# A change to a kernel

A Trainium2 kernel in Tile for eight cores. Each change is traced through the code before it is run; then its result is given, and at the end why.

## The inputs

From the reference program:

~~~python
D_MODEL = 2048
BATCH = 1
SEQ = 512
DEPTH = 1
D_MIX = D_MODEL
D_LRU = D_MIX // 2
D_RWKV = D_MIX - D_LRU
LRU_HEADS = 4
LRU_BLOCK = D_LRU // LRU_HEADS
LRU_CONV = 4
LRU_C = 8.0
RWKV_HEAD = 64
RWKV_HEADS = D_RWKV // RWKV_HEAD
LORA_W = 64
LORA_A = 64
LORA_V = 32
LORA_G = 160
N_SHIFT = 3 * D_RWKV + LORA_W + LORA_A + LORA_G
D_IN = 2 * D_LRU + N_SHIFT
D_FF = 3 * D_MODEL
FFN_CONV = 3
D_PLE = 256
RMS_EPS = 1e-6
LNX_EPS = 64e-5
kernel_name = 'hybrid_rglru_rwkv7_parallel_heads'
~~~

The reference program's inputs, by name, type and shape, before any split over the cores:

~~~text
x: bfloat16 [1, 512, 2048]
p: bfloat16 [1, 1, 512, 256]
ln_mix: bfloat16 [1, 2048]
w_in: bfloat16 [1, 2048, 5408]
w_in_vres: bfloat16 [0, 2048, 32]
mu_shift: bfloat16 [1, 3360]
mu_shift_vres: bfloat16 [0, 32]
conv_a_w: bfloat16 [1, 4, 1024]
conv_a_b: bfloat16 [1, 1024]
lru_wx: bfloat16 [1, 4, 256, 256]
lru_bx: bfloat16 [1, 1024]
lru_wa: bfloat16 [1, 4, 256, 256]
lru_ba: bfloat16 [1, 1024]
lru_lambda: bfloat16 [1, 1024]
lru_norm: bfloat16 [1, 1024]
rwkv_w0: bfloat16 [1, 1024]
rwkv_w2: bfloat16 [1, 64, 1024]
rwkv_a0: bfloat16 [1, 1024]
rwkv_a2: bfloat16 [1, 64, 1024]
rwkv_v0: bfloat16 [0, 1024]
rwkv_v2: bfloat16 [0, 32, 1024]
rwkv_g2: bfloat16 [1, 160, 1024]
rwkv_kk: bfloat16 [1, 1024]
rwkv_ka: bfloat16 [1, 1024]
rwkv_rk: bfloat16 [1, 16, 64]
rwkv_lnx_w: bfloat16 [1, 1024]
rwkv_lnx_b: bfloat16 [1, 1024]
w_o: bfloat16 [1, 2048, 2048]
ln_ffn: bfloat16 [1, 2048]
w_gate: bfloat16 [1, 2048, 6144]
w_up: bfloat16 [1, 2048, 6144]
conv_f_w: bfloat16 [1, 3, 6144]
conv_f_b: bfloat16 [1, 6144]
w_down: bfloat16 [1, 6144, 2048]
ln_ple: bfloat16 [1, 2048]
w_ple_gate: bfloat16 [1, 2048, 2048]
w_ple_proj: bfloat16 [1, 256, 2048]
ln_ple_post: bfloat16 [1, 2048]
ln_final: bfloat16 [2048]
~~~

## The kernel

This version passes the check below. Parts that the changes do not touch are left out, as marked.

~~~python
from contextlib import ExitStack
import concourse.bass as bass
from concourse import mybir
F32 = mybir.dt.float32
F32R = mybir.dt.float32r
F16 = mybir.dt.float16
BF = mybir.dt.bfloat16
I32 = mybir.dt.int32
ALU = mybir.AluOpType
ACT = mybir.ActivationFunctionType
X = mybir.AxisListType.X
ALL8 = ("core_a", "core_b", "hbm")
GROUPS = [list(range(8))]
S = 512
TN = 256
NH = S // TN
NJ = TN // 128
C = 64
SA = 2.0 ** -3
SB = 2.0 ** -4
SF = 2.0 ** -5
SP = 2.0 ** -10
EM = 0.6065306597126334
def input_shard_spec():
    v = (None, ALL8)
    spec = {k: v for k in ("lru_lambda", "lru_norm", "lru_bx", "lru_ba", "rwkv_w0", "rwkv_a0", "rwkv_kk",
                           "rwkv_ka", "rwkv_lnx_w", "rwkv_lnx_b", "ln_ffn", "ln_ple", "ln_ple_post", "conv_f_b")}
    spec["ln_final"] = (ALL8,)
    spec["rwkv_rk"] = (None, ALL8, None)
    for k in ("rwkv_w2", "rwkv_a2", "rwkv_g2", "w_o", "w_gate", "w_up", "w_down", "w_ple_gate", "w_ple_proj", "conv_f_w"):
        spec[k] = (None, None, ALL8)
    spec["lru_wx"] = (None, ("core_a", "core_b"), None, "hbm")
    spec["lru_wa"] = (None, ("core_a", "core_b"), None, "hbm")
    return spec
def kernel(tc, ins, outs):
    nc = tc.nc
    out = outs[0]
    V, A, G, PE = nc.vector, nc.scalar, nc.gpsimd, nc.tensor
    def act(o, i, f, **kw):
        return A.activation(o, i, f, **kw)
    def tt(o, a, b, op, eng=None):
        return (eng or V).tensor_tensor(out=o, in0=a, in1=b, op=op)
    def ts(o, a, s1, s2, op0, op1, eng=None):
        return (eng or V).tensor_scalar(out=o, in0=a, scalar1=s1, scalar2=s2, op0=op0, op1=op1)
    def stt(o, a, s, b, op0, op1):
        return V.scalar_tensor_tensor(out=o, in0=a, scalar=s, in1=b, op0=op0, op1=op1)
    MUL, ADD, SUB, MAX = ALU.mult, ALU.add, ALU.subtract, ALU.max
    with tc.sbuf_pool(name="cst", bufs=1) as cst, tc.sbuf_pool(name="wts", bufs=1) as wts, \
            tc.sbuf_pool(name="hb", bufs=1) as hb, tc.sbuf_pool(name="sml", bufs=2) as sml, \
            tc.psum_pool(name="pz0", bufs=1) as pz0, tc.psum_pool(name="pz1", bufs=1) as pz1, tc.psum_pool(name="pwk0", bufs=2) as pwk0, \
            tc.psum_pool(name="pwk1", bufs=2) as pwk1, tc.psum_pool(name="psm0", bufs=1) as psm0, \
            tc.psum_pool(name="psm1", bufs=1) as psm1, ExitStack() as es:
        pwk, psm, pz = (pwk0, pwk1), (psm0, psm1), (pz0, pz1)
        half = [0]
        nmm = [0]
        def ps_mm():
            nmm[0] += 1
            if nmm[0] % 2:
                return pz[nmm[0] // 2 % 2].tile([128, 2, TN], F32, name="mm")
            return pwk[half[0]].tile([128, 2, TN], F32, name="wk")
        def ps_z():
            return pz[half[0]].tile([128, 2, TN], F32, name="mm")
        def ps_wk(shape=(128, 512), dt=F32):
            return pwk[half[0]].tile(list(shape), dt, name="wk")
        def ps_sm(shape, dt=F32):
            return psm[half[0]].tile(shape, dt, name="sm")
        tmo = es.enter_context(tc.sbuf_pool(name="tmo", bufs=1))
        stage1 = ExitStack()
        wt1 = stage1.enter_context(tc.sbuf_pool(name="wt1", bufs=1))
        lrp = stage1.enter_context(tc.sbuf_pool(name="lrp", bufs=1))
# ... lines 71 to 77 left out
        warm = cst.tile([1, 2], F32, name="warm")
        V.memset(warm[:], 0.0)
        act(warm[:, 0:1], warm[:, 1:2], ACT.Exp)
        idf = cst.tile([128, 128], F32, name="idf")
        G.memset(idf[:], 1.0)
        G.affine_select(out=idf[:], in_=idf[:], pattern=[[-1, 128]], compare_op=ALU.is_equal, fill=0.0, base=0, channel_multiplier=1)
        idb = cst.tile([128, 128], BF, name="idb")
        V.tensor_copy(idb[:], idf[:])
        win = ins["w_in"][0].rearrange("(k p) n -> p k n", p=128)
        tab = cst.tile([1, 8], F32, name="tab")
        V.memset(tab[:], 1.0)
        V.memset(tab[:, 0:1], 0.0)
        pmask = cst.tile([65, 1], F32, name="pmask")
        V.memset(pmask[:], 1.0)
        xo65 = wt1.tile([128, 2048], BF, name="xp")[0:65, :]
# ... lines 93 to 95 left out
        rowA = cst.tile([32, 128], BF, name="rowA")
# ... lines 97 to 100 left out
        rowB = cst.tile([32, 128], BF, name="rowB")
        rowC = cst.tile([32, 128], BF, name="rowC")
        V.memset(rowB[:], 0.0)
        nrow = [0]
        col = {}
        def addrows(name, n, ap, row, eng):
            r = nrow[0]
            eng.dma_start(row[r % 32:r % 32 + n, 0:ap.shape[-1]], ap)
            col[name] = r
            nrow[0] += n
        names = ("mu_rkv", "mu_l0", "mu_l2", "cw0", "cw1", "cb0", "cb1")
        for nm, n in zip(names, (3, 2, 1, 4, 4, 1, 1)):
            col[nm] = nrow[0]
            nrow[0] += n
        for i, nm in enumerate(("rwkv_w0", "rwkv_a0", "rwkv_kk", "rwkv_ka", "lru_bx", "lru_ba", "lru_lambda", "lru_norm")):
# ... lines 116 to 132 left out
        w_l = wt1.tile([128, 16, 384], BF, name="w3")[:, :, 0:288]
        w_z = {}
        zoff = {"k": sown + 3072, "r": sown + 2048, "v": sown + 4096, "xo": sown, "xn": soth, "y": sown + 1024}
        for nm in ("k", "r", "v"):
            w_z[nm] = wt1.tile([128, 16, 128], BF, name="w_" + nm)[:]
        w2 = wts.tile([128, 128], BF, name="w2")
        g2 = wts.tile([128, 2, 128], BF, name="g2")
        lwx = wts.tile([128, 2, 128], BF, name="lwx")
        lwa = wts.tile([128, 2, 128], BF, name="lwa")
        sbit = (spid % 2) * 128
        nbit = (1 - (spid % 2)) * 128
        def gate(dst, src):
            V.tensor_copy(dst, src)
        def load_z(nm):
            nc.sync.dma_start(w_z[nm], win[:, :, bass.ds(zoff[nm], 128)])
        def load_w(stage, src=None):
# ... lines 149 to 161 left out
            else:
                w3 = wt1.tile([128, 16, 384], BF, name="w3")
# ... lines 164 to 176 left out
        idr = cst.tile([128, 128], F32R, name="idr")
        V.tensor_copy(idr[:], idf[:])
        id64 = cst.tile([128, 64], F32, name="id64")
        tt(id64[:], idf[:, 0:64], idf[:, 64:128], ADD)
        id16 = cst.tile([128, 128], F16, name="id16")
        V.tensor_copy(id16[:], idf[:])
        up = cst.tile([128, 128], F16, name="up")
        G.memset(up[:], 1.0)
        G.affine_select(out=up[:], in_=up[:], pattern=[[1, 128]], compare_op=ALU.is_gt, fill=0.0, base=0, channel_multiplier=-1)
        def block_mask(b):
            n = 128 // b
            t = cst.tile([128, 128], F16, name=f"bm{b}")
            G.memset(t[:], 1.0)
            v3 = t[:].rearrange("p (n b) -> p n b", b=b)
            G.affine_select(out=v3, in_=v3, pattern=[[-b, n], [0, b]], compare_op=ALU.is_ge, fill=0.0, base=0, channel_multiplier=1)
            G.affine_select(out=v3, in_=v3, pattern=[[b, n], [0, b]], compare_op=ALU.is_ge, fill=0.0, base=b - 1, channel_multiplier=-1)
            return t
        bm16, bm64 = block_mask(16), block_mask(64)
        gm = cst.tile([128, 4, 128], F16, name="gm")
# ... lines 196 to 200 left out
        off16 = cst.tile([128, 128], F16, name="off16")
        tt(off16[:], bm64[:], bm16[:], SUB)
        bdf = cst.tile([128, 128], F32R, name="bdf")
        V.tensor_copy(bdf[:], bm64[:])
        ones = cst.tile([128, 128], F32, name="ones")
        V.memset(ones[:], 1.0)
        oneb = cst.tile([128, 1], BF, name="oneb")
        V.memset(oneb[:], 1.0)
        smask = cst.tile([128, TN], F32, name="smask")
        V.memset(smask[:], 1.0)
        V.memset(smask[:].rearrange("p (n c) -> p n c", c=C)[:, :, 0:1], 0.0)
        pA = ps_sm([128, 32], BF)
        PE.transpose(pA[:], rowA[:], idb[0:32, 0:32])
        gmix = cst.tile([128, 32], F32, name="gmix")
        V.tensor_copy(gmix[:], pA[:])
        omul = cst.tile([128, 3], F32, name="omul")
        ts(omul[:], gmix[:, 16:19], -1.0, 1.0, MUL, ADD)
        pc = cst.tile([128, 64], F32, name="pc")
        def P(name, i=0):
            r = col[name] + i
            return pc[:, r:r + 1]
        def rsqrt_small(o, x, n, nm, pre=None):
            y = sml.tile([128, n], F32, name=nm + "y")
            t = sml.tile([128, n], F32, name=nm + "t")
            ts(y[:].bitcast(I32), x.bitcast(I32), -0.5, 1597463007.0, MUL, ADD)
            for it in range(2):
                tt(t[:], y[:], y[:], MUL)
                stt(t[:], t[:], -0.5, x, MUL, MUL)
                stt(o if it == 1 else y[:], t[:], 1.5, y[:], ADD, MUL)
        def gather(name, dst, src, pattern):
            with tc.collective(replica_groups=GROUPS, shared_outs=[dst], sems=1) as cc:
                inc = cc.remote_dma_broadcast_einops(dst, src, remote_sem=cc.sems[0], repeat=pattern)
                cc.wait_inc(cc.sems[0], inc, acquire=[dst])
        def gather2(dst, src, sdst, ssrc):
            with tc.collective(replica_groups=GROUPS, shared_outs=[dst, sdst], sems=2) as cc:
                i2 = cc.remote_dma_broadcast_einops(sdst, ssrc, remote_sem=cc.sems[1], repeat="R p f -> S (R p) f")
                i1 = cc.remote_dma_broadcast_einops(dst, src, remote_sem=cc.sems[0], repeat="R p f -> S p R f")
                cc.wait_inc(cc.sems[1], i2, acquire=[sdst])
                cc.wait_inc(cc.sems[0], i1, acquire=[dst])
        ss65 = cst.tile([65, 1], F32, name="ss65")
        rs65 = cst.tile([128, 1], F32, name="rs65")
        v65 = cst.tile([128, 1], F32, name="v65")
        V.memset(v65[:], 1.0)
        j65 = tm1.tile([128, 4, 4, 128], F16, name="gmat")[:].rearrange("p a b n -> p (a b n)")
        ss65b = cst.tile([65, 1], F32, name="ss65b")
        act(j65[0:65, 0:1152], xo65[:, 0:1152], ACT.Square, accum_out=ss65[:])
        V.scalar_tensor_tensor(out=j65[0:65, 1152:2048], in0=xo65[:, 1152:2048], scalar=1.0, in1=xo65[:, 1152:2048],
                               op0=MUL, op1=MUL, accum_out=ss65b[:])
        tt(ss65[:], ss65[:], ss65b[:], ADD)
        ts(v65[0:65, :], ss65[:], 1.0 / 2048, 1e-6, MUL, ADD)
        rsqrt_small(rs65[:], v65[:], 1, "rx")
        tt(rs65[0:65, :], rs65[0:65, :], pmask[:], MUL)
        dg65 = cst.tile([65, 65], F16, name="dg65")
        ts(dg65[:], idf[0:65, 0:65], rs65[0:65, :], None, MUL, ALU.bypass)
        uTo = big.tile([128, 65, 16], F16, name="uTo")
        for kb, kn in ((0, 7), (7, 7), (14, 2)):
            p = ps_mm()
            p3 = p[:].rearrange("p a n -> p (a n)")[:, 0:kn * 65].rearrange("p (k n) -> p k n", k=kn)
            for k in range(kn):
                PE.matmul(p3[:, k, :], lhsT=xo65[:, (kb + k) * 128:(kb + k + 1) * 128], rhs=dg65[:], start=True, stop=True)
            tt(uTo[:].rearrange("p n k -> p k n")[:, kb:kb + kn, :], p3, gmix[:, kb:kb + kn].unsqueeze(2).to_broadcast([128, kn, 65]), MUL)
        uT = wt1.tile([128, 8, 64, 16], F16, name="uT")
        lz = wt1.tile([128, 8, 192], F16, name="lz")
        uTv, uTs = uT[:].rearrange("p r n k -> p r (n k)"), uTo[:, 1:65, :].rearrange("p n k -> p (n k)")
        with tc.collective(replica_groups=GROUPS, shared_outs=[uTv, lz[:]], sems=2) as cc:
            i1 = cc.remote_dma_broadcast_einops(uTv, uTs, remote_sem=cc.sems[0], repeat="R p f -> S p R f")
            lsrc = big.tile([128, 3, 64], F16, name="lsrc")
            V.memset(lsrc[:], 0.0)
            lsh = big.tile([128, 3, 64], F32, name="lsh")
# ... lines 270 to 293 left out
        dcw = wt1.tile([128, 8, 128], BF, name="dcw")
        for i in range(8):
            ts(dcw[:, i, :], idb[:], P(f"cw{i // 4}", i % 4), None, MUL, ALU.bypass)
        NDER = [0]
        der = cst.tile([128, 32], F32, name="der")
        def D(n=1):
            r = NDER[0]
            NDER[0] += n
            return der[:, r:r + n]
# ... lines 303 to 306 left out
        for o, nm in ((hbx, "lru_bx"), (hba, "lru_ba"), (hw0, "rwkv_w0"), (ha0, "rwkv_a0")):
# ... lines 308 to 314 left out
        gffn, gple = D(2), D(2)
# ... lines 316 to 333 left out
        xp = wt1.tile([128, 2048], BF, name="xp")
        xown, pin = (xp[:, i * 1024:(i + 1) * 1024].rearrange("p (t n) -> p t n", t=4) for i in range(2))
# ... lines 336 to 340 left out
        w_o = wts.tile([128, 16, 256], BF, name="w_o")
        gate(w_o[0:1, 0, 0:1], lz[0:1, 0, 0:1])
        nc.sync.dma_start(w_o[:], ins["w_o"][0].rearrange("(k p) n -> p k n", p=128))
        for nm in ("ln_ffn", "ln_ple", "ln_ple_post"):
# ... lines 345 to 348 left out
        zlast = hb.tile([128, 6], F32, name="zlast")
        xprev = hb.tile([128, 2, 3], F16, name="xprev")
        hlast = hb.tile([128, 1], F32, name="hlast")
        V.memset(hlast[:], 0.0)
        gprev = hb.tile([128, 6, 2], F32, name="gprev")
        V.memset(gprev[:], 0.0)
        s16 = [hb.tile([128, 64], F16, name=f"s16_{i}") for i in range(S // C + 1)]
        V.memset(s16[0][:], 0.0)
        xT = hb.tile([128, 2, S], BF, name="xT")
        h1 = hb.tile([128, 2, S], F32, name="h1")
        def stat_row(sqs, nm):
            p = ps_sm([1, TN])
            for i, q in enumerate(sqs):
                PE.matmul(p[:], lhsT=oneb[:], rhs=q, start=i == 0, stop=i == len(sqs) - 1)
            return p
        def bcast_rstd(st8, div, eps, scale, nm):
            p = ps_sm([128, NJ])
            for j in range(NJ):
                PE.matmul(p[:, j:j + 1], lhsT=st8[:, j * 128:(j + 1) * 128], rhs=ones[0:8, 0:1], start=True, stop=True)
            v = sml.tile([128, NJ], F32, name="bv")
            ts(v[:], p[:], 1.0 / div, eps, MUL, ADD)
            r = sml.tile([128, NJ], F32, name="br")
            rsqrt_small(r[:], v[:], NJ, "b")
            if scale != 1.0:
                ts(r[:], r[:], scale, None, MUL, ALU.bypass)
            return bcast_cols(r, nm)
        def bcast_cols(r, nm):
            rx = cur[0].tile([128, NJ, 128], F32R, name="rx")
            V.tensor_copy(rx[:], r[:].unsqueeze(2).to_broadcast([128, NJ, 128]))
            p = ps_sm([128, TN])
            for j in range(NJ):
                PE.matmul(p[:, j * 128:(j + 1) * 128], lhsT=rx[:, j, :], rhs=idr[:], start=True, stop=True)
            o = cur[0].tile([128, TN], F32, name="rb", bufs=3)
            A.copy(o[:], p[:])
            return o
        cur = [None]
        zpp = [None]
        def zproj(w, hf, first):
            if first:
                zpp[0] = ps_z()
            o = zpp[0][:, 0 if first else 1, :]
            for k in range(16):
                PE.matmul(o.rearrange("p (r n) -> p r n", r=4), lhsT=w[:, k, :], rhs=uT[:, 4 * hf:4 * hf + 4, :, k],
                          start=k == 0, stop=k == 15)
            return o
        def shifted(i, p, hf, o, m=128):
            a = hf * TN
            mui = pc[0:m, col["mu_rkv"] + i:col["mu_rkv"] + i + 1]
            t = TS()
            act(t[0:m, :], p, ACT.Copy, scale=omu[0:m, i:i + 1])
            stt(o[:, 1:TN], p[:, 0:TN - 1], mui, t[0:m, 1:TN], MUL, ADD)
            if hf == 0:
                V.tensor_copy(o[:, 0:1], t[0:m, 0:1])
                V.tensor_copy(zlast[0:m, i:i + 1], p[:, TN - 1:TN])
            else:
                stt(o[:, 0:1], zlast[0:m, i:i + 1], mui, t[0:m, 0:1], MUL, ADD)
        def T32(nm):
            return cur[0].tile([128, TN], F32, name=nm)
        def TL():
            return lrp.tile([128, TN], F32, name="ringl", bufs=6)
        def TS():
            return cur[0].tile([128, TN], F32, name="ring", bufs=5)
        def mixer(hf):
            a = hf * TN
            tmp = cur[0]
            half[0] = hf
            kz, rz, vz = T32("kz"), T32("rz"), T32("vz")
            zk = zproj(w_z["k"], hf, True)
            zr = zproj(w_z["r"], hf, False)
            shifted(1, zk, hf, kz[:])
            kkr = TS()
            ts(kkr[:], kz[:], P("rwkv_kk"), None, MUL, ALU.bypass)
            sq = TS()[:].bitcast(F32R)
            act(sq, kkr[:], ACT.Square)
            p = ps_sm([128, NJ, 2])
            for j in range(NJ):
                PE.matmul(p[:, j, :], lhsT=sq[:, j * 128:(j + 1) * 128], rhs=bdf[:].rearrange("p (h n) -> p h n", h=2)[:, :, 0],
                          start=True, stop=True)
            ssk = sml.tile([128, NJ * 2], F32, name="ssk")
            ts(ssk[:], p[:].rearrange("p j h -> p (j h)"), 1e-24, None, MAX, ALU.bypass)
            rk = sml.tile([128, NJ, 2], F32, name="rkk")
            rsqrt_small(rk[:].rearrange("p j h -> p (j h)"), ssk[:], NJ * 2, "rk")
            p = ps_sm([128, TN])
            rkx = TS()[:].bitcast(F32R)
            V.tensor_copy(rkx.rearrange("p (q n) -> p q n", q=NJ * 2),
                          rk[:].rearrange("p j h -> p (j h)").unsqueeze(2).to_broadcast([128, NJ * 2, 64]))
            for j in range(NJ):
                PE.matmul(p[:, j * 128:(j + 1) * 128], lhsT=rkx[:, j * 128:(j + 1) * 128], rhs=idr[:],
                          start=True, stop=True)
            kk = T32("kk")
            tt(kk[:], kkr[:], p[:], MUL)
            shifted(0, zr, hf, rz[:])
# ... lines 441 to 455 left out
            L = TS()
# ... lines 457 to 459 left out
            E = tmp.tile([128, nchunk, C + 1], F32, name="Ep")
# ... lines 461 to 463 left out
            idE = tmp.tile([128, nchunk, 64], F32, name="idE")
            tt(idE[:], id64[:].unsqueeze(1).to_broadcast([128, nchunk, 64]), E[:, :, C:C + 1].to_broadcast([128, nchunk, 64]), MUL, G)
            mt16 = tmp.tile([128, nchunk, 128], F16, name="mt16")
            G.memset(mt16[:], 0.0)
            En = T32("En")
            act(En[:], L[:], ACT.Exp, scale=-1.0)
            kmf = TS()
            act(kmf[:], ta[:], ACT.Identity, scale=hka, bias=oka)
            km = T32("km")
            tt(km[:], kmf[:], kz[:], MUL)
            zv = zproj(w_z["v"], hf, True)
            zxo = zproj(w_z["xo"], hf, False)
            shifted(2, zv, hf, vz[:])
            rkb = tmp.tile([128, TN], F16, name="rkb")
            stt(rkb[:], rz[:], P("rk"), km[:], MUL, MUL)
            p = ps_sm([128, TN])
            PE.matmul(p[:], lhsT=bm64[:], rhs=rkb[:], start=True, stop=True)
            bv = T32("bonv")
            tt(bv[:], vz[:], p[:], MUL)
            aq = tmp.tile([128, NJ, 2, 128], F32R, name="aq")
            ca = lambda i: aq[:, :, i, :].rearrange("p j (e c) -> p j e c", c=C)
# ... lines 485 to 487 left out
            bt = tmp.tile([128, TN], F32R, name="bt")
            kt = tmp.tile([128, TN], F32R, name="kt")
# ... lines 490 to 494 left out
            ch = tmp.tile([128, 4, TN], F16, name="ch")
# ... lines 496 to 503 left out
            tok = tmp.tile([128, 4, NJ, 128], F16, name="tok")
            A.copy(tok[:], ptk[:])
            btok, ktok, atok, vtok = (tok[:, i] for i in range(4))
            NB = NJ * 2
            gmat = tmp.tile([128, NB, 4, 128], F16, name="gmat")
# ... lines 509 to 517 left out
            am = tmp.tile([128, NB, 128], F16, name="am")
# ... lines 519 to 523 left out
            def W4(nm):
                return tmp.tile([128, NB, 128], F16, name="w4", bufs=8)
# ... lines 526 to 531 left out
            def mm4(l, r):
                p = ps_wk()
                for q in range(NB):
                    PE.matmul(p[:, q * 128:(q + 1) * 128], lhsT=l[:, q, :], rhs=r[:, q, :], start=True, stop=True)
                return p[:].rearrange("p (q n) -> p q n", q=NB)
            def cp(p):
                o = W4("cp")
                A.copy(o[:], p)
                return o
            def addto(p, x):
                o = W4("ad")
                tt(o[:], p, x[:], ADD)
                return o
# ... lines 545 to 555 left out
            rt = tmp.tile([128, NB, 2, 64], F16, name="rt")
# ... lines 557 to 566 left out
            wu = tmp.tile([128, NJ, 2, 128], F16, name="wu")
            tt(wu[:].rearrange("p j w (h n) -> p j h w n", h=2), p.rearrange("p (j h) (w n) -> p j h w n", j=NJ, w=2),
               x1[:].rearrange("p (j h) (w n) -> p j h w n", j=NJ, w=2), ADD)
            qh = tmp.tile([128, TN], F16, name="rkb")[:].rearrange("p (j n) -> p j n", j=NJ)
# ... lines 571 to 586 left out
            nn = tmp.tile([128, NJ, 2, 64], F32, name="nn")
# ... lines 588 to 600 left out
            for cI in range(nchunk):
# ... lines 602 to 606 left out
                for h in range(2):
                    hs = slice(64 * h, 64 * h + 64)
                    PE.matmul(py[h][64 * cc:64 * cc + 64, j, :], lhsT=qh[hs, j, 64 * cc:64 * cc + 64], rhs=s16[gI][hs, :],
                              start=False, stop=True, skip_group_check=True)
            yn = tmp.tile([128, NJ, 2, 64], F16, name="yn")
            mv = sml.tile([128, NJ, 2, 2], F32, name="mv")
            for j in range(NJ):
                for h in range(2):
                    bs = sml.tile([128, 6], F32, name="bs")
                    V.bn_stats(out=bs[:], in_=py[h][:, j, :])
                    V.bn_aggr(out=mv[:, j, h, :], in_=bs[:])
            va = sml.tile([128, NJ * 2], F32, name="va")
            ts(va[:], mv[:, :, :, 1].rearrange("p j h -> p (j h)"), 64e-5, None, ADD, ALU.bypass)
            rv = sml.tile([128, NJ * 2], F32, name="rv")
            rsqrt_small(rv[:], va[:], NJ * 2, "ln")
            for j in range(NJ):
                for h in range(2):
                    ts(yn[:, j, h, :], py[h][:, j, :], mv[:, j, h, 0:1], rv[:, 2 * j + h:2 * j + h + 1], SUB, MUL)
            p = ps_sm([128, NJ, 128], F16)
            for j in range(NJ):
                PE.transpose(p[:, j, :], yn[:, j].rearrange("p h n -> p (h n)"), id16[:])
            yt = TS()
            act(yt[:], p[:].rearrange("p j n -> p (j n)"), ACT.Identity, scale=P("lnx_w"), bias=P("lnx_b"))
            tt(yt[:], yt[:], bv[:], ADD)
            pay = tmp.tile([128, 2, TN], F16, name="pay1")
            tt(pay[:, 1, :], yt[:], gg[:], MUL)
            zx = lrp.tile([128, 2, 3 + TN], F16, name="zx")
# ... lines 634 to 641 left out
            yz = lrp.tile([128, TN], F32, name="yz")
# ... lines 643 to 645 left out
            xb16 = lrp.tile([128, 2, TN], F16, name="xb16")
# ... lines 647 to 658 left out
            act(tga[:], p[:, 1, :], ACT.Tanh, scale=0.5, bias=hba)
            ad, a2 = TL(), TL()
            act(ad[:], tga[:], ACT.Exp, scale=c1, bias=c1)
            act(a2[:], tga[:], ACT.Exp, scale=c2, bias=c2)
            ts(a2[:], a2[:], -1.0, 1.0, MUL, ADD, G)
            ts(a2[:], a2[:], 0.0, None, MAX, ALU.bypass, G)
            if hf == 0:
                G.memset(a2[:, 0:1], 1.0)
            mu_ = a2
            ny, nt_ = TL(), TL()
            ts(ny[:].bitcast(I32), a2[:].bitcast(I32), -0.5, 1597463007.0, MUL, ADD)
            for it in range(2):
                tt(nt_[:], ny[:], a2[:], MUL, G)
                tt(nt_[:], nt_[:], ny[:], MUL, G)
                ts(nt_[:], nt_[:], -0.5, 1.5, MUL, ADD, G)
                tt(ny[:], ny[:], nt_[:], MUL, G)
            tt(a2[:], a2[:], ny[:], MUL, G)
            xg = tx
            stt(xg[:], tx[:], 1.0, xb16[:, 0, :], ADD, MUL)
            bi = tx
            stt(bi[:], xg[:], 0.5, mu_[:], MUL, MUL)
            hl = nt_
            V.tensor_tensor_scan(out=hl[:], data0=ad[:], data1=bi[:], initial=hlast[:], op0=MUL, op1=ADD)
            if hf == 0:
# ... lines 683 to 688 left out
            yb = TL()
            stt(yb[:], x2[:], 1.0, yz[:], ADD, MUL)
            tt(yb[:], yb[:], hl[:], MUL, G)
            sqb = lrp.tile([128, TN], BF, name="sqb")
            act(sqb[:], yb[:], ACT.Square, scale=0.5)
            ts(pay[:, 0, :], yb[:], glru, None, MUL, ALU.bypass, G)
            p = stat_row([sqb[:]], "lru")
            st = tmo.tile([1, TN], F32, name="st")
            A.copy(st[:], p[:])
            dst = (hb if hf == 0 else wgu[0]).tile([128, 8, 2 * TN], F16, name=f"gA{hf}")
            sd = hb.tile([8, TN], F32, name=f"sA{hf}")
            gather2(dst[:], pay[:].rearrange("p a n -> p (a n)"), sd[:], st[:])
            return dst, sd
        def outproj(hf, mg, ms):
            a = hf * TN
            tmp = cur[0]
            half[0] = hf
            rb = bcast_rstd(ms, 1024.0, 1e-6, 1.0 / SA, "rbA")
            sqs = []
            u = tmp.tile([128, 2, TN], F16, name="pay2")
            for m in range(2):
                p = ps_mm()
                for i in range(2):
                    for R in range(8):
                        PE.matmul(p[:, i, :], lhsT=w_o[:, i * 8 + R, m * 128:(m + 1) * 128], rhs=mg[:, R, i * TN:(i + 1) * TN],
                                  start=R == 0, stop=R == 7)
                t = T32("op")
                tt(t[:], p[:, 0, :], rb[:], MUL)
                hh = h1[:, m, a:a + TN]
                stt(hh, p[:, 1, :], 1.0 / SB, xT[:, m, a:a + TN], MUL, ADD)
                tt(hh, hh, t[:], ADD)
                ts(u[:, m, :], hh, gffn[:, m:m + 1], None, MUL, ALU.bypass)
                sqb = tmp.tile([128, TN], BF, name="sqb", bufs=2)
                act(sqb[:], hh, ACT.Square)
                sqs.append(sqb)
            p = stat_row([q[:] for q in sqs], "ffn")
            st = tmp.tile([1, TN], F32, name="st")
            A.copy(st[:], p[:])
            dst = (wgu if hf == 0 else late)[0].tile([128, 8, 2 * TN], F16, name=f"gB{hf}")
            sd = hb.tile([8, TN], F32, name=f"sA{hf}")
            gather2(dst[:], u[:].rearrange("p a n -> p (a n)"), sd[:], st[:])
            return dst, sd
        def ffn(hf, ug, us):
            a = hf * TN
            tmp = cur[0]
            half[0] = hf
            rb = bcast_rstd(us, 2048.0, 1e-6, 1.0 / SF, "rbF")
            ao = tmp.tile([128, 6, TN], F16, name="pay3")
            for m in range(6):
                p = ps_mm()
                for i, w in ((0, wg[m // 4]), (1, wu_[m // 4])):
                    for R in range(8):
                        for j in range(2):
                            PE.matmul(p[:, i, :], lhsT=w[:, 2 * R + j, (m % 4) * 128:(m % 4 + 1) * 128], rhs=ug[:, R, j * TN:(j + 1) * TN],
                                      start=R + j == 0, stop=R + j == 8)
                gt = tmp.tile([128, 2 + TN], F32, name="gt")
                V.tensor_copy(gt[:, 0:2], gprev[:, m, :])
                g0 = gt[:, 2:2 + TN]
                tt(g0, p[:, 0, :], rb[:], MUL)
                V.tensor_copy(gprev[:, m, :], gt[:, TN:TN + 2])
                t = T32("cv")
                act(t[:], g0, ACT.Copy, scale=P("cfw", 12 + m))
                stt(t[:], gt[:, 1:1 + TN], P("cfw", 6 + m), t[:], MUL, ADD)
                stt(t[:], gt[:, 0:TN], P("cfw", m), t[:], MUL, ADD)
                act(t[:], t[:], ACT.Gelu_apprx_tanh, bias=P("cfb", m))
                uu = T32("uu")
                tt(uu[:], p[:, 1, :], rb[:], MUL)
                tt(ao[:, m, :], t[:], uu[:], MUL)
            if hf == 0:
                dst = late[0].tile([128, 8, 6 * TN], F16, name="actg0")
            else:
                dst = late[0].tile([128, 8, 6 * TN], F16, name="actg1")
            gather("act", dst[:], ao[:].rearrange("p a n -> p (a n)"), "R p f -> S p R f")
            return dst
        h2sq = {}
        def down(hf, ag):
            a = hf * TN
            tmp = cur[0]
            half[0] = hf
            u = tmp.tile([128, 2, TN], F16, name="ft", bufs=3)
            p = ps_mm()
            sqs = []
            for m in range(2):
                for R in range(8):
# ... lines 773 to 776 left out
                tt(hh, hh, p[:, m, :], ADD)
                ts(u[:, m, :], hh, gple[:, m:m + 1], None, MUL, ALU.bypass)
                sqb = tmp.tile([128, TN], BF, name="sqb", bufs=2)
                act(sqb[:], hh, ACT.Square)
                sqs.append(sqb)
            pr = stat_row([q[:] for q in sqs], "ple")
            st = tmp.tile([1, TN], F32, name="st", bufs=1)
            A.copy(st[:], pr[:])
            dst = (hb if hf == 0 else wgu[0]).tile([128, 8, 2 * TN], F16, name=f"gA{hf}")
            sd = late[0].tile([8, TN], F32, name=f"u4s{hf}")
            gather2(dst[:], u[:].rearrange("p a n -> p (a n)"), sd[:], st[:])
            return dst, sd
        def ple_proj():
            for m in range(2):
                for hf in range(NH):
                    p = ps_mm()
                    for k in range(2):
                        PE.matmul(p[:, 0, :], lhsT=w_pp[:, k, m * 128:(m + 1) * 128], rhs=pT[:, k, hf * TN:(hf + 1) * TN],
                                  start=k == 0, stop=k == 1)
                    act(pp[:, m, hf * TN:(hf + 1) * TN], p[:, 0, :], ACT.Copy, scale=0.5)
        def ple(hf, ug, us):
            a = hf * TN
            tmp = cur[0]
            half[0] = hf
            rb = bcast_rstd(us, 2048.0, 1e-6, 1.0 / SP, "rbP")
            eg = tmp.tile([128, 2, TN], F32, name="eg")
            qs = [[], [], []]
            p = ps_mm()
            for m in range(2):
                for R in range(8):
                    for j in range(2):
                        PE.matmul(p[:, m, :], lhsT=w_pg[:, 2 * R + j, m * 128:(m + 1) * 128], rhs=ug[:, R, j * TN:(j + 1) * TN],
                                  start=R + j == 0, stop=R + j == 8)
                t = T32("tf")
                tt(t[:], p[:, m, :], rb[:], MUL)
                act(t[:], t[:], ACT.Tanh, scale=0.5)
# ... lines 813 to 815 left out
                for i in range(3):
                    q = tmp.tile([128, TN], BF, name=f"pq{i}", bufs=2)
# ... lines 818 to 824 left out
            st = tmp.tile([1, 3 * TN], F32, name="st3", bufs=1)
# ... lines 826 to 828 left out
            sd = late[0].tile([8, 3 * TN], F32, name=f"es{hf}")
            gather("es", sd[:], st[:], "R p f -> S (R p) f")
            p4 = ps_sm([128, NJ, 4])
            for j in range(NJ):
                for i in range(4):
                    src = us[:, j * 128:(j + 1) * 128] if i == 3 else sd[:, i * TN + j * 128:i * TN + (j + 1) * 128]
                    PE.matmul(p4[:, j, i:i + 1], lhsT=src, rhs=ones[0:8, 0:1], start=True, stop=True)
            tq = sml.tile([128, NJ, 4], F32, name="tq")
            V.tensor_copy(tq[:], p4[:])
            v = sml.tile([128, NJ], F32, name="fv")
            r1 = sml.tile([128, NJ], F32, name="fr1")
            ts(v[:], tq[:, :, 0], 1.0 / 2048, 1e-6, MUL, ADD)
            rsqrt_small(r1[:], v[:], NJ, "f1")
            w = sml.tile([128, NJ], F32, name="fw")
            tt(w[:], tq[:, :, 2], r1[:], MUL)
            stt(w[:], tq[:, :, 1], 2.0, w[:], MUL, ADD)
            tt(w[:], w[:], r1[:], MUL)
            tt(w[:], w[:], tq[:, :, 3], ADD)
            ts(w[:], w[:], 1.0 / 2048, 1e-6, MUL, ADD)
            r2 = sml.tile([128, NJ], F32, name="fr2")
            rsqrt_small(r2[:], w[:], NJ, "f2")
            rb1 = bcast_cols(r1, "rb1")
            rb2 = bcast_cols(r2, "rb2")
            fo = tmp.tile([128, 2, TN], BF, name="ft", bufs=3)
            for m in range(2):
                t = T32("tf")
                tt(t[:], eg[:, m, :], rb1[:], MUL)
                tt(t[:], t[:], h1[:, m, a:a + TN], ADD)
                stt(fo[:, m, :], t[:], P("ln_final", m), rb2[:], MUL, MUL)
            pt = ps_wk((128, NJ, 2, 128), BF)
            for j in range(NJ):
                for m in range(2):
                    PE.transpose(pt[:, j, m, :], fo[:, m, j * 128:(j + 1) * 128], idb[:])
            ft = tmp.tile([128, NJ * 256], BF, name="ft", bufs=3)
            V.tensor_copy(ft[:], pt[:].rearrange("p j m n -> p (j m n)"))
            og = (wgu if hf == 0 else late)[0].tile([128, 8, NJ * 256], BF, name=f"gB{hf}")
            gather("o", og[:], ft[:], "R p f -> S p R f")
            for j in range(NJ):
                r0 = a + j * 128
                (nc.sync if j == 0 else nc.scalar).dma_start(
                    out[0, r0:r0 + 128, :].rearrange("p (r c) -> p r c", r=8), og[:, :, j * 256:(j + 1) * 256])
        late = [tmo]
        cur[0] = tm0
        mg = [mixer(0)]
        tm0x.close()
        wgup = es.enter_context(tc.sbuf_pool(name="wgu", bufs=1, side="right"))
        wgu = [wgup]
        wg = [wgup.tile([128, 16, 512], BF, name="w_g")]
        wu_ = [wgup.tile([128, 16, 512], BF, name="w_u")]
        def load_gu(dst, nm, c0, c1, nq):
            r = 16 // nq
            for q in range(nq):
                nc.sync.dma_start(dst[:, q * r:(q + 1) * r, :],
                                  ins[nm][0, q * r * 128:(q + 1) * r * 128, c0:c1].rearrange("(k p) n -> p k n", p=128))
        load_gu(wg[0], "w_gate", 0, 512, 2)
        load_gu(wu_[0], "w_up", 0, 512, 2)
        cur[0] = tm1
        mg.append(mixer(1))
        for m in range(2):
            for hf in range(NH):
                half[0] = hf
                p = ps_sm([128, TN], BF)
                for j in range(NJ):
                    PE.transpose(p[:, j * 128:(j + 1) * 128], xown[:, hf * NJ + j, m * 128:(m + 1) * 128], idb[:])
                A.copy(xT[:, m, hf * TN:(hf + 1) * TN], p[:])
        pT = hb.tile([128, 2, S], BF, name="pT")
        for m in range(2):
            for hf in range(NH):
                half[0] = hf
                p = ps_sm([128, TN], BF)
                for j in range(NJ):
                    PE.transpose(p[:, j * 128:(j + 1) * 128], pin[:, hf * NJ + j, m * 128:(m + 1) * 128], idb[:])
                A.copy(pT[:, m, hf * TN:(hf + 1) * TN], p[:])
        pC = ps_sm([128, 32], BF)
        PE.transpose(pC[:], rowC[:], idb[0:32, 0:32])
        V.tensor_copy(pc[:, 32:64], pC[:])
        ts(gffn, pc[:, col["ln_ffn"]:col["ln_ffn"] + 2], SF, None, MUL, ALU.bypass)
        ts(gple, pc[:, col["ln_ple"]:col["ln_ple"] + 2], SP, None, MUL, ALU.bypass)
        xpool.close()
        tm1x.close()
        stage1.close()
        with tc.sbuf_pool(name="late", bufs=1) as lt, tc.sbuf_pool(name="tmpl", bufs=2) as tl:
            cur[0], late[0] = tl, lt
            wg.append(lt.tile([128, 16, 256], BF, name="w_g2"))
            wu_.append(lt.tile([128, 16, 256], BF, name="w_u2"))
            load_gu(wg[1], "w_gate", 512, 768, 1)
            load_gu(wu_[1], "w_up", 512, 768, 1)
            pp = lt.tile([128, 2, S], F32, name="pp")
            w_pp = lt.tile([128, 2, 256], BF, name="w_pp")
            nc.sync.dma_start(w_pp[:], ins["w_ple_proj"][0].rearrange("(k p) n -> p k n", p=128))
            cur[0] = tmo
            ug = [outproj(hf, *mg[hf]) for hf in range(NH)]
            w_pg = wts.tile([128, 16, 256], BF, name="w_o")
            nc.sync.dma_start(w_pg[:], ins["w_ple_gate"][0].rearrange("(k p) n -> p k n", p=128))
            ag = [ffn(0, *ug[0])]
            ple_proj()
            ag.append(ffn(1, *ug[1]))
            cur[0] = tl
            w_da = wgup.tile([128, 32, 256], BF, name="w_g")
            w_db = lt.tile([128, 16, 256], BF, name="w_g2")
# ... lines 929 to 936 left out
~~~

## The check

Each version is built for the chip and then run in the instruction-level simulator with its race detector on. The run must end, and the outputs must be finite and agree with the reference within bounds. A version can fail by a data race, a semaphore race, a deadlock, NaN or inf, wrong values, a read of memory that it has not written, or a refusal by the build. The simulator fills memory that was never written with NaN and refuses most reads of bytes that still belong to an earlier tile. Tile gives a tile its slot at its first write; tiles of one tag take their slots in the order in which the code first writes them, while other ready work may be reordered; a deadlock over slots is found when the kernel is built.

## Change 1, to the kernel above

~~~diff
--- before.py
+++ after.py
@@ -44,7 +44,7 @@
         return (eng or V).tensor_scalar(out=o, in0=a, scalar1=s1, scalar2=s2, op0=op0, op1=op1)
     def stt(o, a, s, b, op0, op1):
         return V.scalar_tensor_tensor(out=o, in0=a, scalar=s, in1=b, op0=op0, op1=op1)
-    MUL, ADD, SUB, MAX = ALU.mult, ALU.add, ALU.subtract, ALU.max
+    MUL, ADD, SUB, MAX, POW = ALU.mult, ALU.add, ALU.subtract, ALU.max, ALU.pow
     with tc.sbuf_pool(name="cst", bufs=1) as cst, tc.sbuf_pool(name="wts", bufs=1) as wts, \
             tc.sbuf_pool(name="hb", bufs=1) as hb, tc.sbuf_pool(name="sml", bufs=2) as sml, \
             tc.psum_pool(name="pz0", bufs=1) as pz0, tc.psum_pool(name="pz1", bufs=1) as pz1, tc.psum_pool(name="pwk0", bufs=2) as pwk0, \
@@ -219,14 +219,15 @@
         def P(name, i=0):
             r = col[name] + i
             return pc[:, r:r + 1]
-        def rsqrt_small(o, x, n, nm, pre=None):
-            y = sml.tile([128, n], F32, name=nm + "y")
-            t = sml.tile([128, n], F32, name=nm + "t")
-            ts(y[:].bitcast(I32), x.bitcast(I32), -0.5, 1597463007.0, MUL, ADD)
-            for it in range(2):
-                tt(t[:], y[:], y[:], MUL)
-                stt(t[:], t[:], -0.5, x, MUL, MUL)
-                stt(o if it == 1 else y[:], t[:], 1.5, y[:], ADD, MUL)
+        phalf = cst.tile([128, 2], F32, name="phalf")
+        V.memset(phalf[:, 0:1], 0.5)
+        V.memset(phalf[:, 1:2], -0.5)
+        def pwr(o, a, i):
+            sh = list(a.shape)
+            e = phalf[0:sh[0], i:i + 1]
+            for _ in sh[2:]:
+                e = e.unsqueeze(1)
+            return G.tensor_tensor(out=o, in0=a, in1=e.to_broadcast(sh), op=POW)
         def gather(name, dst, src, pattern):
             with tc.collective(replica_groups=GROUPS, shared_outs=[dst], sems=1) as cc:
                 inc = cc.remote_dma_broadcast_einops(dst, src, remote_sem=cc.sems[0], repeat=pattern)
@@ -248,7 +249,7 @@
                                op0=MUL, op1=MUL, accum_out=ss65b[:])
         tt(ss65[:], ss65[:], ss65b[:], ADD)
         ts(v65[0:65, :], ss65[:], 1.0 / 2048, 1e-6, MUL, ADD)
-        rsqrt_small(rs65[:], v65[:], 1, "rx")
+        pwr(rs65[0:65, :], v65[0:65, :], 1)
         tt(rs65[0:65, :], rs65[0:65, :], pmask[:], MUL)
         dg65 = cst.tile([65, 65], F16, name="dg65")
         ts(dg65[:], idf[0:65, 0:65], rs65[0:65, :], None, MUL, ALU.bypass)
@@ -365,10 +366,10 @@
             p = ps_sm([128, NJ])
             for j in range(NJ):
                 PE.matmul(p[:, j:j + 1], lhsT=st8[:, j * 128:(j + 1) * 128], rhs=ones[0:8, 0:1], start=True, stop=True)
-            v = sml.tile([128, NJ], F32, name="bv")
+            v = sml.tile([128, NJ], F32, name=f"bv{half[0]}")
             ts(v[:], p[:], 1.0 / div, eps, MUL, ADD)
-            r = sml.tile([128, NJ], F32, name="br")
-            rsqrt_small(r[:], v[:], NJ, "b")
+            r = sml.tile([128, NJ], F32, name=f"br{half[0]}")
+            pwr(r[:], v[:], 1)
             if scale != 1.0:
                 ts(r[:], r[:], scale, None, MUL, ALU.bypass)
             return bcast_cols(r, nm)
@@ -386,7 +387,7 @@
         def zproj(w, hf, first):
             if first:
                 zpp[0] = ps_z()
-            o = zpp[0][:, 0 if first else 1, :]
+            o = ps_wk()[:, 0:TN] if first is None else zpp[0][:, 0 if first else 1, :]
             for k in range(16):
                 PE.matmul(o.rearrange("p (r n) -> p r n", r=4), lhsT=w[:, k, :], rhs=uT[:, 4 * hf:4 * hf + 4, :, k],
                           start=k == 0, stop=k == 15)
@@ -413,8 +414,8 @@
             tmp = cur[0]
             half[0] = hf
             kz, rz, vz = T32("kz"), T32("rz"), T32("vz")
-            zk = zproj(w_z["k"], hf, True)
-            zr = zproj(w_z["r"], hf, False)
+            zk = zproj(w_z["k"], hf, None)
+            zr = zproj(w_z["r"], hf, True)
             shifted(1, zk, hf, kz[:])
             kkr = TS()
             ts(kkr[:], kz[:], P("rwkv_kk"), None, MUL, ALU.bypass)
@@ -424,10 +425,10 @@
             for j in range(NJ):
                 PE.matmul(p[:, j, :], lhsT=sq[:, j * 128:(j + 1) * 128], rhs=bdf[:].rearrange("p (h n) -> p h n", h=2)[:, :, 0],
                           start=True, stop=True)
-            ssk = sml.tile([128, NJ * 2], F32, name="ssk")
-            ts(ssk[:], p[:].rearrange("p j h -> p (j h)"), 1e-24, None, MAX, ALU.bypass)
             rk = sml.tile([128, NJ, 2], F32, name="rkk")
-            rsqrt_small(rk[:].rearrange("p j h -> p (j h)"), ssk[:], NJ * 2, "rk")
+            ssk = sml.tile([128, NJ, 2], F32, name="ssk")
+            ts(ssk[:], p[:], 1e-24, None, MAX, ALU.bypass)
+            pwr(rk[:], ssk[:], 1)
             p = ps_sm([128, TN])
             rkx = TS()[:].bitcast(F32R)
             V.tensor_copy(rkx.rearrange("p (q n) -> p q n", q=NJ * 2),
@@ -471,8 +472,8 @@
             act(kmf[:], ta[:], ACT.Identity, scale=hka, bias=oka)
             km = T32("km")
             tt(km[:], kmf[:], kz[:], MUL)
-            zv = zproj(w_z["v"], hf, True)
-            zxo = zproj(w_z["xo"], hf, False)
+            zv = zproj(w_z["v"], hf, None)
+            zxo = zproj(w_z["xo"], hf, True)
             shifted(2, zv, hf, vz[:])
             rkb = tmp.tile([128, TN], F16, name="rkb")
             stt(rkb[:], rz[:], P("rk"), km[:], MUL, MUL)
@@ -615,10 +616,9 @@
                     bs = sml.tile([128, 6], F32, name="bs")
                     V.bn_stats(out=bs[:], in_=py[h][:, j, :])
                     V.bn_aggr(out=mv[:, j, h, :], in_=bs[:])
-            va = sml.tile([128, NJ * 2], F32, name="va")
-            ts(va[:], mv[:, :, :, 1].rearrange("p j h -> p (j h)"), 64e-5, None, ADD, ALU.bypass)
             rv = sml.tile([128, NJ * 2], F32, name="rv")
-            rsqrt_small(rv[:], va[:], NJ * 2, "ln")
+            ts(rv[:], mv[:, :, :, 1].rearrange("p j h -> p (j h)"), 64e-5, None, ADD, ALU.bypass)
+            pwr(rv[:], rv[:], 1)
             for j in range(NJ):
                 for h in range(2):
                     ts(yn[:, j, h, :], py[h][:, j, :], mv[:, j, h, 0:1], rv[:, 2 * j + h:2 * j + h + 1], SUB, MUL)
@@ -660,19 +660,18 @@
             ad, a2 = TL(), TL()
             act(ad[:], tga[:], ACT.Exp, scale=c1, bias=c1)
             act(a2[:], tga[:], ACT.Exp, scale=c2, bias=c2)
-            ts(a2[:], a2[:], -1.0, 1.0, MUL, ADD, G)
-            ts(a2[:], a2[:], 0.0, None, MAX, ALU.bypass, G)
-            if hf == 0:
-                G.memset(a2[:, 0:1], 1.0)
-            mu_ = a2
+            ts(a2[:], a2[:], -1.0, 1.0, MUL, ADD)
+            ts(a2[:], a2[:], 0.0, None, MAX, ALU.bypass)
             ny, nt_ = TL(), TL()
             ts(ny[:].bitcast(I32), a2[:].bitcast(I32), -0.5, 1597463007.0, MUL, ADD)
             for it in range(2):
-                tt(nt_[:], ny[:], a2[:], MUL, G)
-                tt(nt_[:], nt_[:], ny[:], MUL, G)
-                ts(nt_[:], nt_[:], -0.5, 1.5, MUL, ADD, G)
-                tt(ny[:], ny[:], nt_[:], MUL, G)
-            tt(a2[:], a2[:], ny[:], MUL, G)
+                tt(nt_[:], ny[:], a2[:], MUL)
+                stt(nt_[:], nt_[:], -0.5, ny[:], MUL, MUL)
+                stt(ny[:], nt_[:], 1.5, ny[:], ADD, MUL)
+            tt(a2[:], a2[:], ny[:], MUL)
+            if hf == 0:
+                V.memset(a2[:, 0:1], 1.0)
+            mu_ = a2
             xg = tx
             stt(xg[:], tx[:], 1.0, xb16[:, 0, :], ADD, MUL)
             bi = tx
@@ -693,8 +692,10 @@
             act(sqb[:], yb[:], ACT.Square, scale=0.5)
             ts(pay[:, 0, :], yb[:], glru, None, MUL, ALU.bypass, G)
             p = stat_row([sqb[:]], "lru")
-            st = tmo.tile([1, TN], F32, name="st")
+            st = lrp.tile([1, TN], F32, name="stm")
             A.copy(st[:], p[:])
+            return pay, st
+        def mixer_send(hf, pay, st):
             dst = (hb if hf == 0 else wgu[0]).tile([128, 8, 2 * TN], F16, name=f"gA{hf}")
             sd = hb.tile([8, TN], F32, name=f"sA{hf}")
             gather2(dst[:], pay[:].rearrange("p a n -> p (a n)"), sd[:], st[:])
@@ -705,14 +706,15 @@
             half[0] = hf
             rb = bcast_rstd(ms, 1024.0, 1e-6, 1.0 / SA, "rbA")
             sqs = []
-            u = tmp.tile([128, 2, TN], F16, name="pay2")
+            nft = 1 if hf == 0 else 3
+            u = tmp.tile([128, 2, TN], F16, name="ft", bufs=nft)
             for m in range(2):
-                p = ps_mm()
+                p = ps_wk((128, 2, TN))
                 for i in range(2):
                     for R in range(8):
                         PE.matmul(p[:, i, :], lhsT=w_o[:, i * 8 + R, m * 128:(m + 1) * 128], rhs=mg[:, R, i * TN:(i + 1) * TN],
                                   start=R == 0, stop=R == 7)
-                t = T32("op")
+                t = T32("tf")
                 tt(t[:], p[:, 0, :], rb[:], MUL)
                 hh = h1[:, m, a:a + TN]
                 stt(hh, p[:, 1, :], 1.0 / SB, xT[:, m, a:a + TN], MUL, ADD)
@@ -722,7 +724,7 @@
                 act(sqb[:], hh, ACT.Square)
                 sqs.append(sqb)
             p = stat_row([q[:] for q in sqs], "ffn")
-            st = tmp.tile([1, TN], F32, name="st")
+            st = tmp.tile([1, TN], F32, name="st", bufs=1)
             A.copy(st[:], p[:])
             dst = (wgu if hf == 0 else late)[0].tile([128, 8, 2 * TN], F16, name=f"gB{hf}")
             sd = hb.tile([8, TN], F32, name=f"sA{hf}")
@@ -735,7 +737,7 @@
             rb = bcast_rstd(us, 2048.0, 1e-6, 1.0 / SF, "rbF")
             ao = tmp.tile([128, 6, TN], F16, name="pay3")
             for m in range(6):
-                p = ps_mm()
+                p = pz[m % 2].tile([128, 2, TN], F32, name="mm")
                 for i, w in ((0, wg[m // 4]), (1, wu_[m // 4])):
                     for R in range(8):
                         for j in range(2):
@@ -766,7 +768,7 @@
             tmp = cur[0]
             half[0] = hf
             u = tmp.tile([128, 2, TN], F16, name="ft", bufs=3)
-            p = ps_mm()
+            p = ps_wk((128, 2, TN))
             sqs = []
             for m in range(2):
                 for R in range(8):
@@ -789,7 +791,7 @@
         def ple_proj():
             for m in range(2):
                 for hf in range(NH):
-                    p = ps_mm()
+                    p = pwk0.tile([128, 2, TN], F32, name="wk")
                     for k in range(2):
                         PE.matmul(p[:, 0, :], lhsT=w_pp[:, k, m * 128:(m + 1) * 128], rhs=pT[:, k, hf * TN:(hf + 1) * TN],
                                   start=k == 0, stop=k == 1)
@@ -801,7 +803,7 @@
             rb = bcast_rstd(us, 2048.0, 1e-6, 1.0 / SP, "rbP")
             eg = tmp.tile([128, 2, TN], F32, name="eg")
             qs = [[], [], []]
-            p = ps_mm()
+            p = ps_z()
             for m in range(2):
                 for R in range(8):
                     for j in range(2):
@@ -838,7 +840,7 @@
             v = sml.tile([128, NJ], F32, name="fv")
             r1 = sml.tile([128, NJ], F32, name="fr1")
             ts(v[:], tq[:, :, 0], 1.0 / 2048, 1e-6, MUL, ADD)
-            rsqrt_small(r1[:], v[:], NJ, "f1")
+            pwr(r1[:], v[:], 1)
             w = sml.tile([128, NJ], F32, name="fw")
             tt(w[:], tq[:, :, 2], r1[:], MUL)
             stt(w[:], tq[:, :, 1], 2.0, w[:], MUL, ADD)
@@ -846,7 +848,7 @@
             tt(w[:], w[:], tq[:, :, 3], ADD)
             ts(w[:], w[:], 1.0 / 2048, 1e-6, MUL, ADD)
             r2 = sml.tile([128, NJ], F32, name="fr2")
-            rsqrt_small(r2[:], w[:], NJ, "f2")
+            pwr(r2[:], w[:], 1)
             rb1 = bcast_cols(r1, "rb1")
             rb2 = bcast_cols(r2, "rb2")
             fo = tmp.tile([128, 2, TN], BF, name="ft", bufs=3)
@@ -869,7 +871,19 @@
                     out[0, r0:r0 + 128, :].rearrange("p (r c) -> p r c", r=8), og[:, :, j * 256:(j + 1) * 256])
         late = [tmo]
         cur[0] = tm0
-        mg = [mixer(0)]
+        mg = [mixer_send(0, *mixer(0))]
+        pT = hb.tile([128, 2, S], BF, name="pT")
+        for src, dst in ((xown, xT), (pin, pT)):
+            p = pz0.tile([128, 2, S], BF, name="mm")
+            for m in range(2):
+                for j in range(4):
+                    PE.transpose(p[:, m, j * 128:(j + 1) * 128], src[:, j, m * 128:(m + 1) * 128], idb[:])
+            A.copy(dst[:], p[:])
+        pC = pz0.tile([128, 32], BF, name="mm")
+        PE.transpose(pC[:], rowC[:], idb[0:32, 0:32])
+        V.tensor_copy(pc[:, 32:64], pC[:])
+        ts(gffn, pc[:, col["ln_ffn"]:col["ln_ffn"] + 2], SF, None, MUL, ALU.bypass)
+        ts(gple, pc[:, col["ln_ple"]:col["ln_ple"] + 2], SP, None, MUL, ALU.bypass)
         tm0x.close()
         wgup = es.enter_context(tc.sbuf_pool(name="wgu", bufs=1, side="right"))
         wgu = [wgup]
@@ -883,27 +897,10 @@
         load_gu(wg[0], "w_gate", 0, 512, 2)
         load_gu(wu_[0], "w_up", 0, 512, 2)
         cur[0] = tm1
-        mg.append(mixer(1))
-        for m in range(2):
-            for hf in range(NH):
-                half[0] = hf
-                p = ps_sm([128, TN], BF)
-                for j in range(NJ):
-                    PE.transpose(p[:, j * 128:(j + 1) * 128], xown[:, hf * NJ + j, m * 128:(m + 1) * 128], idb[:])
-                A.copy(xT[:, m, hf * TN:(hf + 1) * TN], p[:])
-        pT = hb.tile([128, 2, S], BF, name="pT")
-        for m in range(2):
-            for hf in range(NH):
-                half[0] = hf
-                p = ps_sm([128, TN], BF)
-                for j in range(NJ):
-                    PE.transpose(p[:, j * 128:(j + 1) * 128], pin[:, hf * NJ + j, m * 128:(m + 1) * 128], idb[:])
-                A.copy(pT[:, m, hf * TN:(hf + 1) * TN], p[:])
-        pC = ps_sm([128, 32], BF)
-        PE.transpose(pC[:], rowC[:], idb[0:32, 0:32])
-        V.tensor_copy(pc[:, 32:64], pC[:])
-        ts(gffn, pc[:, col["ln_ffn"]:col["ln_ffn"] + 2], SF, None, MUL, ALU.bypass)
-        ts(gple, pc[:, col["ln_ple"]:col["ln_ple"] + 2], SP, None, MUL, ALU.bypass)
+        m1 = mixer(1)
+        cur[0] = tmo
+        ug = [outproj(0, *mg[0])]
+        mg.append(mixer_send(1, *m1))
         xpool.close()
         tm1x.close()
         stage1.close()
@@ -916,8 +913,9 @@
             pp = lt.tile([128, 2, S], F32, name="pp")
             w_pp = lt.tile([128, 2, 256], BF, name="w_pp")
             nc.sync.dma_start(w_pp[:], ins["w_ple_proj"][0].rearrange("(k p) n -> p k n", p=128))
+            cur[0] = tl
+            ug.append(outproj(1, *mg[1]))
             cur[0] = tmo
-            ug = [outproj(hf, *mg[hf]) for hf in range(NH)]
             w_pg = wts.tile([128, 16, 256], BF, name="w_o")
             nc.sync.dma_start(w_pg[:], ins["w_ple_gate"][0].rearrange("(k p) n -> p k n", p=128))
             ag = [ffn(0, *ug[0])]
~~~

### Trace

1. Hunks in diff order.
 - `POW` is added to the alias line.
 - `rsqrt_small` (Vector, `sml` tags `…y`/`…t`) goes. `phalf` [128,2] in `cst` and `pwr` on GpSimd come.
 - `rs65` is written on partitions 0:65 only.
 - `bcast_rstd`: tags `bv0/bv1`, `br0/br1`.
 - `zproj` gets a `None` case in `ps_wk()`. k and v move to tag `wk`; r and xo move to half 0 of an `mm` tile.
 - `ssk` becomes [128,2,2]. `va` goes and `rv` is raised to the power in place.
 - The RG-LRU square root moves from GpSimd to Vector, with the column-0 memset after it.
 - `mixer` is split, with `st` now `lrp` tag `stm`; `mixer_send` is new.
 - `outproj`: `pay2`→`ft`, `op`→`tf`, PSUM `wk`, `st` with `bufs=1`.
 - PSUM sources of `ffn`, `down`, `ple_proj` and `ple` change.
 - The `xT`/`pT`/`pC` transposes move before `mixer(1)`, in `pz0`.
 - `outproj(0)` runs before `mixer_send(1)`; `outproj(1)` runs in `tl`.

2. `pwr` operands. For `v65[0:65, :]`, `sh=[65,1]`, `e=phalf[0:65,1:2]`, no unsqueeze, broadcast to [65,1]. For `ssk[:]`, `sh=[128,2,2]`, one `unsqueeze(1)` gives [128,1,1], broadcast to [128,2,2]. For `rv`, [128,4]. Could any operand lie in PSUM, which GpSimd cannot access? `ssk`, `v`, `rv`, `w`, `v65` are all SBUF; the PSUM reads stay in `ts(ssk[:], p[:], …)` and `ts(v[:], p[:], …)` on Vector. `phalf` columns 0 and 1 are both memset before any use. The Trainium skill does not say whether GpSimd's two-tensor form takes a power; nothing printed makes it illegal, so this stays a residual risk.

3. Values of the power. `ssk >= 1e-24` gives at most 1e12, finite. `v` and `rv` have 1e-6 or 64e-5 added to a non-negative quantity. `w` is a mean square of the final sum plus 1e-6, positive. Index 1 is -0.5 and every call passes 1. In-place `pwr(rv[:], rv[:], 1)` reads each element before writing it. Nothing negative reaches the power.

4. Do `rs65` rows 65 to 127 get read unwritten? Printed readers are `tt(rs65[0:65, :], …)` and `dg65` through `rs65[0:65, :]`. Both stop at 65. `rk[:]` is fully written before its 4-column rearrange, and [128,2,2] flattens in the same order j, h.

5. A removed function could still be called. All printed calls (`rx`, `b`, `rk`, `ln`, `f1`, `f2`) are replaced. The omitted lines give no evidence of another.

6. PSUM budget: pz0 1, pz1 1, pwk0 2, pwk1 2, psm0 1, psm1 1 = 8 banks. `ps_wk()` is 512 fp32 = 2 KiB and the [128,2,TN] `wk` tile is also 2 KiB. The new [128,2,S] BF tile is 2·512·2 = 2048 bytes, one bank. No tag outgrows its bank.

7. `zproj` by hand, hf=0. `zk`: `first is None`, so `if first:` is skipped and `o` is `wk` columns 0:256. `zr`: True allocates `mm` in pz0, half 0. `shifted(1, zk…)` frees zk. `shifted(0, zr…)` frees the `mm` tile. `zv` takes the next `wk`, `zxo` a new `mm`. Does `zxo` wait for a tile whose reader comes later? Its predecessor's reader `shifted(0, zr, …)` is already issued, so no cycle. Does zv starve `wk`? `shifted(2, zv, hf, vz[:])` follows at once and the later `wk` tiles come after it. `zxo` lives in `mm` until the branch at `zx`, as long as its pair tile did before. Each zproj group has `start=k == 0`, and the bank now holds one fewer group. hf=1 is the same on pz1/pwk1.

8. RG-LRU square root. Old: nt = ny·a·ny, then -0.5·nt+1.5, then ny·nt. New: `nt=ny*a2`; `stt(nt,nt,-0.5,ny,MUL,MUL)` gives -0.5·a·ny²; `stt(ny,nt,1.5,ny,ADD,MUL)` gives (nt+1.5)·ny. Equal. With a2=0, ny is large but finite, nt is 0, and the final product is 0. Column 0 of hf=0 formerly became sqrt(1)=1; now `V.memset(a2[:, 0:1], 1.0)` comes after the product, and `mu_ = a2` is bound before its use in `bi`. It still uses four `TL()` tiles, so ring depth 6 sees the same demand.

9. `mixer`/`mixer_send`. `stm` in `lrp` has one slot; mixer(1)'s copy needs mixer(0)'s gather to have read it, and `mixer_send(0, …)` is issued before `mixer(1)`. `pay` of hf 1 lives in tm1; `mixer_send(1, *m1)` stands before `tm1x.close()` and `stage1.close()`. Its `dst` is in `wgu[0]`, which exists by then. These sources stay live until sent.

10. Moved transposes. Old source block `hf*NJ + j` went to column hf*256+j*128; new `src[:, j]` goes to column j*128 for j=0..3: (hf 1, j 0) was block 2 at column 256, now j=2 at 256. Same map. Partition axis is 128, `idb` is BF as the source is. Each output run is 128 two-byte elements, even and 4-byte aligned, so every element lands at its address. The bits these transposes clear harm no one: no partial sum is open in this bank. `mm` in pz0 has one slot for the x tile, the p tile and `pC`; each is copied out before the next one's first write, and mixer(0)'s z tiles have their readers behind them. `xown`, `pin` and `rowC` are filled in code before `mixer(0)`, and wt1 is still open.

11. New early reads in `outproj(0)`: `w_o` is loaded before the mixers. `xT` is written in step 10, `gffn` from `pc[:, 32:64]` just after `pC`. `mg[0]` is gathered by `mixer_send(0, …)`. `h1` is written before it is read. All have writers ahead.

12. Slots across the reordered gathers. `sA0` in `hb` is first written by mixer_send(0), read by `bcast_rstd(ms…)`, then rewritten by outproj(0)'s gather. The read precedes the second allocation. `sA1` has the same pattern one half later. `gB0` and `gA1` are different tags in `wgu`. All cores issue gA0, gB0, gA1, gB1 in one order, and gB0 needs only gA0, so no core waits for a gather that its peers place later. No cycle appears.

13. Pool tags in `outproj`. hf 0 runs with cur=tmo: `ft` bufs=1, one `u`, read by the gather. hf 1 runs with cur=tl: `ft` bufs=3, agreeing with `down` and `ple`; `st` bufs=1 agrees with `down`, `sqb` bufs=2 likewise, `rb` 3. In tmo, `tf` has one slot for m=0 and m=1; `tt(hh, hh, t[:], ADD)` frees it each trip. `sqb` has two slots for two tiles, freed by `stat_row`. w_pg reuses `w_o` only after `outproj(1)` in code order.

14. Space. `stm` adds 1024 bytes to lrp. `sml` loses six y/t pairs at 2 slots × 32 bytes (768) and `va` (64), and gains `bv`/`br` per half (128); `phalf` is 32. Net is about +350 bytes in stage 1. `pay2`→`ft` and `op`→`tf` are equal sizes. `tl` gets tags that down and ple already make. The total cannot be formed, but growth is small.

15. Remaining PSUM users. `ffn` alternates `pz[m % 2]`: m=0 pz0, m=1 pz1, m=5 pz1; each is read by the two `tt` of its trip. In `ple`, `ps_z` holds m=0 and m=1 in one bank; m=0's sum is finished when m=1's start clears the bits, so data stays. `down` is partly left out, but only its allocation changes. `ple_proj` takes and frees one `wk` per trip.

16. Weighing. No race, open slot cycle, unwritten read or value change was traced. The riskiest new access is the early `outproj(0)` read of `gffn` and `xT`, closed by the moved `ts(gffn, …)` and `A.copy(dst[:], p[:])` lines. What is left is GpSimd's power being refused, or an SBUF total already at the edge. The forecast is a pass.

Verdict before the run: it passes the check (chance of passing: 77 in 100).

### Result

The version passed the check.

## Why change 1 passed

A near version produced NaN or inf:

~~~text
concourse.bass_interp.WorkerFailure: Worker process crashed during simulation: 2 (exit code 1), 7 (exit code 1), 8 (exit code 1)
Worker 2 raised bass_rust.NonfiniteError: ringl_910 has 1 nonfinite elements, 0.0030517578125%
(The other workers' errors are in this exception's `raised`, and on stderr.)
~~~

From that version to this one (the hunks that bear on the fault; 11 others are left out):

~~~diff
--- before.py
+++ after.py
@@ -666,6 +666,6 @@
             ts(ny[:].bitcast(I32), a2[:].bitcast(I32), -0.5, 1597463007.0, MUL, ADD)
             for it in range(2):
-                tt(nt_[:], ny[:], ny[:], MUL)
-                stt(nt_[:], nt_[:], -0.5, a2[:], MUL, MUL)
+                tt(nt_[:], ny[:], a2[:], MUL)
+                stt(nt_[:], nt_[:], -0.5, ny[:], MUL, MUL)
                 stt(ny[:], nt_[:], 1.5, ny[:], ADD, MUL)
             tt(a2[:], a2[:], ny[:], MUL)
~~~

The fragile place is the RG-LRU square root on Vector, where `ts(a2[:], a2[:], 0.0, None, MAX, ALU.bypass)` can leave an exact 0. For that element the seed `1597463007.0`, read as float bits, is about 1.3e19.

The near version began each trip with `tt(nt_[:], ny[:], ny[:], MUL)`. Trip 1 gives about 1.7e38, still finite. Times `a2` it is 0, and adding 1.5 raises `ny` to about 2.0e19. Trip 2 squares that to about 3.9e38, beyond fp32's maximum of about 3.4e38, so inf appears; inf times 0 would then be NaN.

The message fits: `ringl_910` carries the tag that `TL()` makes, and 0.0030517578125% of a 128 by 256 tile is one element. That it is the `nt_` tile is likely; the message names only the tag.

This version computes `tt(nt_[:], ny[:], a2[:], MUL)` first, so 0 enters before any square. `nt_` stays 0, `ny` ends near 3.0e19, and the final `tt(a2[:], a2[:], ny[:], MUL)` gives 0. The old GpSimd loop used the same order. The removed `rsqrt_small` did square first, but its printed inputs carried an epsilon or the 1e-24 floor. The rule is fp32 range applied to the code's own arithmetic.

The trace in hindsight. The forecast was right. Step 8 decided it: "With a2=0, ny is large but finite, nt is 0" is the true reason, although it did not work out that squaring `ny` first would overflow on the second trip. Step 16 ranked the early `outproj(0)` reads as the riskiest access instead. Step 10's claim that `xown`, `pin` and `rowC` are filled before `mixer(0)`, and step 5's on further `rsqrt_small` calls, rest on left-out lines. The pass settles both for this build, along with the open doubts of steps 2 and 14: the builder accepts the power on GpSimd, and SBUF has room. The power's behaviour on a chip is not run.

To carry over. When a fast inverse square root with a bit-trick seed is rewritten or fused, trace an input of exactly 0 through every intermediate of every iteration: multiplying by the input before squaring the estimate keeps it in fp32 range.
